# A change to a kernel

A Trainium2 kernel in raw Bass for eight cores. Each change is traced through the code before it is run; then its result is given, and at the end why.

## The inputs

From the reference program:

~~~python
D_MODEL = 1024
BATCH = 8
SEQ = 2048
DEPTH = 2
DEC_BATCH = 128
DEC_SEQ = 8
PAST_LEN = 16384
PAGE_SIZE = 128
LRU_WIDTH = 3 * D_MODEL // 2
LRU_BLOCKS = 8
LRU_BLOCK = LRU_WIDTH // LRU_BLOCKS
LRU_CONV = 4
LRU_C = 8.0
GLA_HEADS = 4
GLA_DK = D_MODEL // (2 * GLA_HEADS)
GLA_DV = D_MODEL // GLA_HEADS
GLA_RANK = 16
GLA_TAU = 16.0
GLA_CHUNK = 64
D_FF = ((8 * D_MODEL // 3 + 127) // 128) * 128
FFN_CONV = 3
NORM_EPS = 1e-6
IN_SIZES = (LRU_WIDTH, LRU_WIDTH, GLA_HEADS * GLA_DK, GLA_HEADS * GLA_DK, GLA_HEADS * GLA_DV,
            GLA_HEADS * GLA_DV, GLA_RANK, D_MODEL, D_MODEL)
N_IN = sum(IN_SIZES)
kernel_name = "hybrid_rglru_gla_convffn_adaln_step"
def setup_inputs(seed: int = 0) -> dict:
    key = jax.random.key(seed)
    ks = iter(jax.random.split(key, 40))
    f32 = jnp.float32
    def nrm(shape, scale=1.0):
        return jax.random.normal(next(ks), shape, f32) * scale
    D = D_MODEL
    a0 = jax.random.uniform(next(ks), (DEPTH, LRU_WIDTH), f32, 0.9, 0.999)
    s = a0 ** (1.0 / LRU_C)
    lam = jnp.log(s) - jnp.log1p(-s)
    return {
        'x_prompt': nrm((BATCH, SEQ, D)),
        'x_sample': nrm((DEC_BATCH, DEC_SEQ, D)),
        'c_prompt': nrm((BATCH, D)),
        'c_sample': nrm((DEC_BATCH, D)),
        'state_lru_h': nrm((DEPTH, DEC_BATCH, LRU_WIDTH)),
        'state_lru_conv': nrm((DEPTH, DEC_BATCH, LRU_CONV - 1, LRU_WIDTH)),
        'state_gla': nrm((DEPTH, DEC_BATCH, GLA_HEADS, GLA_DK, GLA_DV)),
        'state_ffn_conv': nrm((DEPTH, DEC_BATCH, FFN_CONV - 1, D_FF)),
        'ada_w': nrm((DEPTH, D, 6 * D), 0.3 * D ** -0.5),
        'ada_b': nrm((DEPTH, 6 * D), 0.01),
        'norm_mix_g': 1.0 + nrm((DEPTH, D), 0.02),
        'norm_ffn_g': 1.0 + nrm((DEPTH, D), 0.02),
        'w_in': nrm((DEPTH, D, N_IN), D ** -0.5),
        'lru_conv_w': nrm((DEPTH, LRU_CONV, LRU_WIDTH), LRU_CONV ** -0.5),
        'lru_conv_b': nrm((DEPTH, LRU_WIDTH), 0.01),
        'lru_wa': nrm((DEPTH, LRU_BLOCKS, LRU_BLOCK, LRU_BLOCK), LRU_BLOCK ** -0.5),
        'lru_ba': nrm((DEPTH, LRU_WIDTH), 0.01),
        'lru_wx': nrm((DEPTH, LRU_BLOCKS, LRU_BLOCK, LRU_BLOCK), LRU_BLOCK ** -0.5),
        'lru_bx': nrm((DEPTH, LRU_WIDTH), 0.01),
        'lru_lambda': lam,
        'gla_w_lr': nrm((DEPTH, GLA_RANK, GLA_HEADS * GLA_DK), GLA_RANK ** -0.5),
        'gla_b_lr': nrm((DEPTH, GLA_HEADS * GLA_DK), 0.01),
        'gla_norm_g': 1.0 + nrm((DEPTH, GLA_DV), 0.02),
        'w_branch_a': nrm((DEPTH, LRU_WIDTH, D), LRU_WIDTH ** -0.5),
        'w_branch_b': nrm((DEPTH, GLA_HEADS * GLA_DV, D), (GLA_HEADS * GLA_DV) ** -0.5),
        'w_out': nrm((DEPTH, D, D), D ** -0.5),
        'ffn_w_up': nrm((DEPTH, D, 2 * D_FF), D ** -0.5),
        'ffn_conv_w': nrm((DEPTH, FFN_CONV, D_FF), FFN_CONV ** -0.5),
        'ffn_conv_b': nrm((DEPTH, D_FF), 0.01),
        'ffn_w_down': nrm((DEPTH, D_FF, D), D_FF ** -0.5),
        'final_norm_g': 1.0 + nrm((D,), 0.02),
    }
~~~

## The kernel

This version passes the check below. Parts that the changes do not touch are left out, as marked.

~~~python
import numpy as np
from contextlib import ExitStack
import concourse.bass as bass
import concourse.mybir as mybir
from concourse.bass_utils import run_bass_kernel_spmd
F32 = mybir.dt.float32
BF16 = mybir.dt.bfloat16
AF = mybir.ActivationFunctionType
ALU = mybir.AluOpType
MUL, ADD = ALU.mult, ALU.add
NCORES = 8
D = 1024
# ... lines 13 to 18 left out
V_ADAB, V_GMIX, V_GFFN, V_LCW, V_LCB, V_LBA, V_LBX, V_LLAM, V_BLR, V_FCW, V_FCB, V_GFIN, NV = \
    0, 48, 56, 64, 112, 124, 136, 148, 160, 164, 230, 252, 260
GROUPS = [(0, 6, False), (6, 6, False), (12, 4, True)]
NG = len(GROUPS)
NMAX = 768
# ... lines 24 to 27 left out
GN = [768, 768, 640]
# ... lines 29 to 47 left out
    def up(self, *key):
        assert key not in self.now, key
        self.n += self.step
        self.now[key] = self.n
        return self.sem, self.step
    def mark(self, *key):
        self.now[key] = self.n
    def at(self, *key):
        if self.book.final:
            return self.sem, self.known[key]
        return self.sem, self.step
class Ring:
    def __init__(self, tiles):
        self.tiles, self.i, self.free, self.place, self.was = tiles, 0, [None] * len(tiles), {}, {}
    def give(self, key, sig, *done):
        self.give_at(self.i % len(self.tiles), key, sig, *done)
        self.i += 1
    def give_at(self, i, key, sig, *done):
# ... lines 66 to 68 left out
        self.free[i] = (sig, done)
# ... lines 70 to 74 left out
class Banks:
    RANGES = {"X": (0, 1, 2), "L": (3, 4), "G": (5, 6, 7), "H": (3, 5, 6, 7), "all": range(8), "out": range(6), "dn": range(4)}
    def __init__(self, tiles):
        self.tiles, self.free, self.place, self.i = tiles, [None] * len(tiles), {}, {}
    def take(self, name, key, sig, *done):
# ... lines 80 to 82 left out
        return self.take_bank(nums[i % len(nums)], key, sig, *done)
    def take_bank(self, i, key, sig, *done):
        was, self.free[i] = self.free[i], (sig, done)
# ... lines 86 to 106 left out
def program(book):
# ... lines 108 to 112 left out
    dx = [din("x%d" % g, (128, 8, GN[g])) for g in range(NG)]
    dcT = din("cT", (128, 8, 17))
    dvec = din("vec", (2, 128, NV))
# ... lines 116 to 140 left out
    with ExitStack() as ctx:
        def sb(name, shape, dt=F32):
            return ctx.enter_context(nc.sbuf_tensor(name, list(shape), dt))
        def sig(name, step=1):
            return Sig(book, ctx, nc, name, step)
        xTf = sb("xT", (128, 8 * NMAX))
        xT = xTf[:, :].rearrange("p (k n) -> p k n", n=NMAX)
# ... lines 148 to 155 left out
        actT = [U[:, 0:22 * n].rearrange("p (c n) -> p c n", n=n) for n in GN]
        smpT = U[:, 17920:17920 + 1536].bitcast(F32)
        slab_t = [sb("slab%d" % i, (128, 4096), BF16)[:, :] for i in range(5)]
        GF = sb("GF", (128, 16 * WMAX), BF16)
        gf_t = [GF[:, i * 2 * WMAX:(i + 1) * 2 * WMAX].bitcast(F32) for i in range(8)]
        xb_t = [sb("xb%d" % i, (128, WMAX), BF16)[:, :] for i in range(6)]
        kes_t = [sb("kes%d" % i, (128, 512), BF16)[:, :] for i in range(2)]
        atm_t = [sb("atm%d" % i, (128, 512), BF16)[:, :] for i in range(2)]
        ONB = sb("ONB", (128, 3 * 1024), BF16)
        on_t = [ONB[:, i * 1024:(i + 1) * 1024] for i in range(3)]
        QD = [[R2[:, h * n:(h + 1) * n] for h in range(4)] for n in GN]
        KD = [[R2[:, (4 + h) * n:(5 + h) * n] for h in range(4)] for n in GN]
        og1_t, modg_t = GF[:, 0:4096], GF[:, 4096:6144]
        scg_t = [R2[:, i * 2048:(i + 1) * 2048] for i in range(3)]
        l_t = [xTf[:, i * WMAX:(i + 1) * WMAX] for i in range(16)] + \
              [R2[:, 6144 + i * 2 * WMAX:6144 + (i + 1) * 2 * WMAX].bitcast(F32) for i in range(8)]
        kee = sb("kee", (128, 512), BF16)
        km_t = [sb("km%d" % i, (128, 512), BF16)[:, :] for i in range(2)]
        s0f_t = [GF[:, i * 1024:(i + 1) * 1024].bitcast(F32).rearrange("p (s v) -> p s v", v=256) for i in range(4)]
        qdm_t = [GF[:, 4096 + i * 512:4608 + i * 512].rearrange("p (s t) -> p s t", t=32) for i in range(2)]
        os_t = [GF[:, 5120 + i * 512:5632 + i * 512].bitcast(F32) for i in range(2)] + \
               [U[:, 19456 + i * 512:19968 + i * 512].bitcast(F32) for i in range(2)]
        s0b_t = [R2[:, 5120 + i * 512:5120 + (i + 1) * 512].rearrange("p (s v) -> p s v", v=256) for i in range(2)] + \
                [U[:, 20992:21504].rearrange("p (s v) -> p s v", v=256)]
        vec = [sb("vecs%d" % l, (128, NV)) for l in range(2)]
        gn = [sb("gns%d" % l, (128, 256)) for l in range(2)]
        der = [sb("der%d" % l, (128, 52)) for l in range(2)]
        cT = gf_t[1][:, 0:136].rearrange("p (k s) -> p k s", s=17)
        scT = sb("scT", (128, 8, 17), BF16)
        modT = [sb("modT%d" % l, (128, 48, 17)) for l in range(2)]
        A1 = [sb("A1_%d" % l, (128, 8, 17)) for l in range(2)]
        A2 = [sb("A2_%d" % l, (128, 8, 17)) for l in range(2)]
        S32 = [sb("S32_%d" % l, (128, 4, 256)) for l in range(2)]
        Sbf = [sb("Sbf%d" % l, (128, 4, 256), BF16) for l in range(2)]
        HS = [sb("HS%d" % l, (128, 12)) for l in range(2)]
        HH = [[sb("HH%d_%d" % (l, i), (128, 8, 3), BF16) for i in range(2)] for l in range(2)]
        LHo = sb("LHo", (128, 12, 3))
        FHo = sb("FHo", (128, 22, 2))
        identf = gf_t[0][:, 0:128]
        identb = sb("identb", (128, 128), BF16)
        onesb = sb("onesb", (128, 128), BF16)
        maskP = sb("maskP", (128, 128))
        maskS = sb("maskS", (128, 128))
        M16 = sb("M16", (128, 16))
        M4 = sb("M4", (128, 4))
        Rp = sb("Rp", (128, WMAX))
        lrT = sb("lrT", (16, NMAX), BF16)
        wlri = [sb("wlri%d" % l, (128, 8, 16), BF16) for l in range(2)]
        wlr = sb("wlr", (16, 512), BF16)
        lhs_t = smpT[:, 0:192].rearrange("p (c s) -> p c s", s=16)
        lcs_t = smpT[:, 192:768].rearrange("p (c s j) -> p c s j", s=16, j=3)
        ONF = ONB[:, :].bitcast(F32)
        fcs_t = ONF[:, 0:704].rearrange("p (c s j) -> p c s j", s=16, j=2)
        fco_t = ONF[:, 704:1408].rearrange("p (c s j) -> p c s j", s=16, j=2)
        Dt = sb("Dt", (128, 4, 6))
        Ds = sb("Ds", (128, 4, 16))
        hz = sb("hz", (128, 16))
        ssq = sb("ssq", (128, 24))
        junk = sb("junk", (128, 256), BF16)
        warm = sb("warm", (128, 64))
        epsc = sb("epsc", (128, 1))
        banks = Banks([ctx.enter_context(nc.psum_tensor("ps%d" % i, [128, 512], F32))[:, :] for i in range(8)])
        konst = sig("konst")
        in_vec, in_c, in_lri, in_wlr = sig("in_vec", 16), sig("in_c", 16), sig("in_lri", 16), sig("in_wlr", 16)
        in_x = [sig("in_x%d" % k, 16) for k in range(8)]
        re_x = [sig("re_x%d" % k, 16) for k in range(8)]
        st_x, st_y = sig("st_x", 16), sig("st_y", 16)
        in_lc, in_fc = sig("in_lc", 16), sig("in_fc", 16)
        out_lc, out_fc, out_S, out_p = sig("out_lc", 16), sig("out_fc", 16), sig("out_S", 16), sig("out_p", 16)
        landed = [sig("landed%d" % i, 16) for i in range(5)]
        landed_og, landed_mod = sig("landed_og", 16), sig("landed_mod", 16)
        landed_mg = [sig("landed_mg%d" % i, 16) for i in range(3)]
        s0_in = [sig("s0_in%d" % i, 16) for i in range(4)]
        s0_out = [sig("s0_out%d" % i, 16) for i in range(4)]
        set_act, set_dve = sig("set_act"), sig("set_dve")
        mod_pe, mod_dve = sig("mod_pe"), sig("mod_dve")
        nrm_pe, nrm_act, nrm_dve, halo = sig("nrm_pe"), sig("nrm_act"), sig("nrm_dve"), sig("halo")
        gla_pe, gla_act, gla_dve, gla_pool = sig("gla_pe"), sig("gla_act"), sig("gla_dve"), sig("gla_pool")
        lru_pe, lru_act, lru_dve, lru_pool = sig("lru_pe"), sig("lru_act"), sig("lru_dve"), sig("lru_pool")
        mrg_pe, mrg_act, mrg_dve = sig("mrg_pe"), sig("mrg_act"), sig("mrg_dve")
        prj_pe, prj_dve = sig("prj_pe"), sig("prj_dve")
        ffn_pe, ffn_act, ffn_dve = sig("ffn_pe"), sig("ffn_act"), sig("ffn_dve")
        def smp(g):
            return GROUPS[g][2]
        def ntile(g):
            return GROUPS[g][1] + (1 if smp(g) else 0)
        def unit(u):
            return u // 2, u % 2
        TA = [{2: [0], 3: [1], 4: [2], 5: [3], 6: [4], 7: [5]}] * 2 + [{2: [0], 3: [1], 4: [2], 5: [3]}]
        TN = [{4: [0], 5: [1], 6: [2], 7: [3], 8: [4, 5]}] * 2 + [{4: [0], 5: [1], 6: [2], 7: [3], 8: [4]}]
        GATES = [{6: [0], 7: [1]}] * 2 + [{8: [0, 1]}]
        SH = {3: [0], 4: [1], 5: [2], 6: [3]}
        def og_items(g, u):
            if smp(g):
                return [(4 * (u - 2) + cc, b) for cc in range(4) for b in range(2)] if u in (2, 3) else []
            return [(4 * (u % 2) + cc, u // 2 - 1) for cc in range(4)] if 1 < u < 6 else []
        def mods_br(l, g, u):
            if g or u > 5:
                return []
            places = ["", "g", "gDDBB", "g", "gCCEE", "g"]
            h = (8, 10)[l] + sum(len(s) for s in places[:u])
            return [(h + i, x) for i, x in enumerate(places[u])]
        def tiles_at(g, u):
            return TA[g].get(u, [])
        def next_tile(g, u):
            return TA[g].get(u + 1, [])
        def merge_order():
            return [(0, 0), (1, 0), (0, 1), (1, 1)] + [(m, b) for m in range(2, 8) for b in range(2)]
        def heads_s(g, u):
            return SH.get(u, []) if smp(g) else []
        def up_items():
            first = [(f, b) for b in range(2) for f in range(4)]
            return first + [(f, b) for f in range(4, 22) for b in range(2)]
        def dn_order():
            return [(mo, b) for mo in range(5) for b in range(2)] + [(mo, b) for b in range(2) for mo in range(5, 8)]
        def next_norm(l, g):
            return (1, g, 0) if l == 0 else (1, g, 2)
        slabs = Ring([(slab_t[i], landed[i]) for i in range(5)])
        scgs = Ring([(scg_t[i], landed_mg[i]) for i in range(3)])
        modgs = Ring([(modg_t, landed_mod)])
        mod_at = {}
        gfs = Ring(gf_t)
        xbs = Ring(xb_t)
        kess, atms, ons, kms, qdms = Ring(kes_t), Ring(atm_t), Ring(on_t), Ring(km_t), Ring(qdm_t)
        s0fs = Ring([(s0f_t[i], s0_in[i], s0_out[i]) for i in range(4)])
        s0bs = Ring(s0b_t)
        Ts, Ms, Is, Gs, XCs = Ring(l_t[0:4]), Ring(l_t[4:8]), Ring(l_t[8:12]), Ring(l_t[12:16] + l_t[22:23]), Ring(l_t[16:22])
        xps = Ring([l_t[23][:, 0:192], l_t[23][:, 192:384]])
        def place_norm(l, g, which, order=None, blocks=range(2)):
# ... lines 285 to 398 left out
            for j in range(12):
                for (lm, h) in mods_at("ffn", l, g, j, 12):
                    scgs.give(("mod", lm, h), mod_pe, lm, h)
                    mod_at[(lm, h)] = (scgs, ("mod", lm, h), 0)
            if l == 0:
                place_norm(1, g, 0, dn_order())
            else:
                if g + 1 < NG:
                    place_norm(0, g + 1, 0)
                place_norm(1, g, 2, dn_order())
        for g in range(NG):
            for l in range(2):
                place(l, g)
        def proj(e, out, wv, col0, src, c0, w, kc=8):
            for k in range(kc):
                mm = e.matmul(out[:, :w], lhsT=wv[:, k, col0:col0 + 128], rhs=src[:, k, c0:c0 + w], start=k == 0, stop=k == kc - 1)
            return mm
        def slab(name, l, g):
            if name == "og1" and not smp(g):
                return og1_t, landed_og.at(l, g)
            t, land = slabs.of(name, l, g)
            return t, land.at(name, l, g)
        def pool_setup(e):
            e.memset(identf, 1.0).then_inc(*konst.up("i0"))
            e.wait_ge(*konst.at("i0"))
            e.affine_select(out=identf, in_=identf, pattern=[[1, 128]], compare_op=ALU.is_equal,
                            fill=0.0, base=0, channel_multiplier=-1).then_inc(*konst.up("i1"))
            e.memset(onesb[:], 1.0).then_inc(*konst.up("ones"))
            e.memset(maskP[:], 1.0).then_inc(*konst.up("p0"))
            e.memset(maskS[:], 1.0).then_inc(*konst.up("s0"))
            e.memset(M16[:], 1.0).then_inc(*konst.up("m0"))
            e.memset(Rp[:], 1.0).then_inc(*konst.up("rp0"))
            e.memset(epsc[:], EPS).then_inc(*konst.up("eps"))
            e.wait_ge(*konst.at("eps"))
            e.tensor_copy(out=identb[:], in_=identf).then_inc(*konst.up("ib"))
            e.affine_select(out=maskP[:], in_=maskP[:], pattern=[[1, 128]], compare_op=ALU.is_ge,
                            fill=0.0, base=0, channel_multiplier=-1).then_inc(*konst.up("p1"))
            mS3 = v3(maskS[:], 8)
            e.affine_select(out=mS3, in_=mS3, pattern=[[-8, 16], [0, 8]], compare_op=ALU.is_ge,
                            fill=0.0, base=0, channel_multiplier=1).then_inc(*konst.up("s1"))
            e.affine_select(out=M16[:], in_=M16[:], pattern=[[-8, 16]], compare_op=ALU.is_ge,
                            fill=0.0, base=0, channel_multiplier=1).then_inc(*konst.up("m1"))
            e.memset(v3(Rp[:], 128)[:, :, 0:1], 0.0).then_inc(*konst.up("rp1"))
            e.wait_ge(*konst.at("m1"))
            e.affine_select(out=mS3, in_=mS3, pattern=[[8, 16], [0, 8]], compare_op=ALU.is_ge,
                            fill=0.0, base=7, channel_multiplier=-1).then_inc(*konst.up("s2"))
            e.affine_select(out=M16[:], in_=M16[:], pattern=[[8, 16]], compare_op=ALU.is_ge,
                            fill=0.0, base=7, channel_multiplier=-1).then_inc(*konst.up("m2"))
            e.wait_ge(*konst.at("m2"))
            e.tensor_tensor(out=M4[:], in0=M16[:, 0:4], in1=M16[:, 4:8], op=ADD).then_inc(*konst.up("q1"))
            e.wait_ge(*konst.at("q1"))
            e.tensor_tensor(out=M4[:], in0=M4[:], in1=M16[:, 8:12], op=ADD).then_inc(*konst.up("q2"))
            e.wait_ge(*konst.at("q2"))
            e.tensor_tensor(out=M4[:], in0=M4[:], in1=M16[:, 12:16], op=ADD).then_inc(*konst.up("q3"))
            e.affine_select(out=mS3, in_=mS3, pattern=[[8, 16], [1, 8]], compare_op=ALU.is_ge,
                            fill=0.0, base=0, channel_multiplier=-1).then_inc(*konst.up("s3"))
            for l in range(2):
                e.memset(S32[l][:], 0.0).then_inc(*konst.up("S", l))
                e.memset(Sbf[l][:], 0.0).then_inc(*konst.up("Sb", l))
                e.memset(HS[l][:], 0.0).then_inc(*konst.up("HS", l))
                for i in range(2):
                    e.memset(HH[l][i][:], 0.0).then_inc(*konst.up("HH", l, i))
# ... lines 461 to 483 stand in the diff
                e.tensor_scalar(out=der[l][:, 12:24], in0=der[l][:, 0:12], scalar1=-8.0, scalar2=None, op0=MUL).then_inc(*set_dve.up("m8", l))
                e.tensor_scalar(out=der[l][:, 24:28], in0=vec[l][:, V_BLR:V_BLR + 4], scalar1=-1.0, scalar2=None, op0=MUL)
                e.tensor_scalar(out=der[l][:, 28:40], in0=vec[l][:, V_LBA:V_LBA + 12], scalar1=0.5, scalar2=None, op0=MUL)
                e.tensor_scalar(out=der[l][:, 40:52], in0=vec[l][:, V_LBX:V_LBX + 12], scalar1=0.5, scalar2=None, op0=MUL)
                e.wait_ge(*set_dve.at("m8", l))
                e.tensor_scalar(out=der[l][:, 0:12], in0=der[l][:, 0:12], scalar1=-4.0, scalar2=None, op0=MUL).then_inc(*set_dve.up("der", l))
        def pool_slab(e, name, l, g, src, n):
            t, land = slabs.of(name, l, g)
            wait_if(e, slabs.before(name, l, g))
            e.dma_start(out=t[:, 0:n], in_=src).then_inc(*land.up(name, l, g))
        def pool_mod_first(e):
            for h in (4, 5, 6, 7, 0, 1, 2, 3):
                pool_mod(e, 0, h)
        def pool_mod(e, l, h):
            ring, key, half = mod_at[(l, h)]
            t, land = ring.of(*key)
            if half == 0:
                wait_if(e, ring.before(*key))
            e.dma_start(out=t[:, 2048 * half:2048 * half + 2048], in_=dada[l, h]).then_inc(*land.up("mod", l, h))
        def pe_mod(e, l, h, name="all"):
            pe_mods(e, l, [h], name)
        def pe_mods(e, l, hs, name):
            if hs[0] == 4 and l == 0:
                e.wait_ge(*set_act.at("sc"))
            ps, was = banks.take(name, ("mods", l, hs[0]), mod_dve, l, hs[-1])
            wait_if(e, was)
            for i, h in enumerate(hs):
                ring, key, half = mod_at[(l, h)]
                t, land = ring.of(*key)
                e.wait_ge(*land.at("mod", l, key[2] if ring is not slabs else key[2] + 1))
                wv = slab_k(t[:, 2048 * half:2048 * half + 2048], 8, 256)
                pv = ps[:, 34 * i:34 * i + 34].rearrange("p (m s) -> p m s", s=17)
                mod_in[(l, h)] = pv, hs[-1]
                for mi in range(2):
                    for k in range(8):
                        mm = e.matmul(pv[:, mi, :], lhsT=wv[:, k, mi * 128:(mi + 1) * 128], rhs=scT[:, k, :], start=k == 0, stop=k == 7)
                mm.then_inc(*mod_pe.up(l, h))
        mod_in = {}
        def dve_mod(e, l, h):
            pv, last = mod_in[(l, h)]
            e.wait_ge(*mod_pe.at(l, last))
            e.tensor_tensor(out=modT[l][:, 2 * h:2 * h + 2, :], in0=pv, in1=bc3(vec[l][:, V_ADAB + 2 * h:V_ADAB + 2 * h + 2], 17),
                            op=ADD).then_inc(*mod_dve.up(l, h, "whole"))
            if 8 <= h < 12:
                e.wait_ge(*mod_dve.at(l, h, "whole"))
                e.tensor_scalar(out=modT[l][:, 2 * h:2 * h + 2, :], in0=modT[l][:, 2 * h:2 * h + 2, :], scalar1=0.5, scalar2=None,
                                op0=MUL).then_inc(*mod_dve.up(l, h))
            else:
                mod_dve.mark(l, h)
            if h in (7, 19):
                i = 0 if h == 7 else 1
                At, sc_off, gcol = ((A1[l], 8, V_GMIX), (A2[l], 32, V_GFFN))[i]
                e.wait_ge(*mod_dve.at(l, h))
                e.tensor_scalar(out=At[:], in0=modT[l][:, sc_off:sc_off + 8, :], scalar1=1.0, scalar2=None, op0=ADD).then_inc(*mod_dve.up(l, "one", i))
                e.wait_ge(*mod_dve.at(l, "one", i))
                e.tensor_tensor(out=At[:], in0=At[:], in1=bc3(vec[l][:, gcol:gcol + 8], 17), op=MUL).then_inc(*mod_dve.up(l, "fin", i))
        def sp_x(e, g):
            for k in range(8):
                if k == 0:
# ... lines 543 to 548 stand in the diff
                t, land = slabs.of("mod", 0, 2)
                e.wait_ge(*land.at("mod", 0, 3))
            for k in range(8):
                e.dma_start(out=xT[:, k, c0:c0 + w], in_=dx[0][:, k, c0:c0 + w]).then_inc(*in_x[k].up(0, b))
        def sp_store_x(e, g):
            for (mo, b) in dn_order():
                c0, w = BLOCKS[g][b][0:2]
                e.wait_ge(*prj_dve.at(0, g, "dn", mo, b))
                e.dma_start(out=xsc[g][:, mo, c0:c0 + w], in_=xT[:, mo, c0:c0 + w]).then_inc(*st_x.up(g, mo, b))
        def sp_reload_x(e, l, g):
            e.wait_ge(*lru_dve.at(l, g, "yA", 7, 2))
            if l == 1:
                e.wait_ge(*st_x.at(g, 7, 1))
            for k in range(8):
                e.wait_ge(*mrg_dve.at(l, g, "add", max(k - 1, 0), 1))
                e.dma_start(out=xT[:, k, 0:GN[g]], in_=(dx if l == 0 else xsc)[g][:, k, :]).then_inc(*re_x[k].up(l, g))
        def sp_store_y(e, g):
            for b in range(2):
                c0, w = BLOCKS[g][b][0:2]
                for k in range(8):
                    e.wait_ge(*nrm_dve.at(1, g, 2, "y", b, k))
                    e.dma_start(out=oy[g][:, k, c0:c0 + w], in_=xT[:, k, c0:c0 + w]).then_inc(*st_y.up(g, b, k))
        def x_of(l, which, g):
            return x2T if (l, which) == (0, 0) and g > 0 else xT
        def x_ready(l, g, which, k, b):
            if which == 1:
                return prj_dve.at(l, g, "out", k, b)
            if which == 0 and l == 0:
                return in_x[k].at(g, b)
            return prj_dve.at(0 if which == 0 else 1, g, "dn", k, b)
        def pe_ss(e, l, g, which, b, k, bank):
            w = BLOCKS[g][b][1]
            if k == 0:
                done = (nrm_dve, l, g, 2, "y", b, 7) if which == 2 else (nrm_dve, l, g, which, "free", b)
                ss, was = banks.take_bank(bank, ("ss", l, g, which, b), *done)
                wait_if(e, was)
            ss = banks.of("ss", l, g, which, b)
            e.wait_ge(*nrm_act.at(l, g, which, "sq", b, k))
            e.matmul(ss[:, :w], lhsT=onesb[:], rhs=xbs.of("sq", l, g, which, b, k)[:, :w], start=k == 0, stop=k == 7).then_inc(*nrm_pe.up(l, g, which, b, k))
        def act_sq(e, l, g, which, b, k):
            c0, w = BLOCKS[g][b][0:2]
            wait_if(e, xbs.before("sq", l, g, which, b, k))
            e.wait_ge(*x_ready(l, g, which, k, b))
            e.activation(out=xbs.of("sq", l, g, which, b, k)[:, :w], in_=x_of(l, which, g)[:, k, c0:c0 + w],
                         func=AF.Square).then_inc(*nrm_act.up(l, g, which, "sq", b, k))
        def act_rs(e, l, g, which, b):
            w = BLOCKS[g][b][1]
            ss = banks.of("ss", l, g, which, b)
            e.wait_ge(*nrm_pe.at(l, g, which, b, 7))
            e.activation(out=ss[:, :w], in_=ss[:, :w], func=AF.Ln, scale=1.0 / D, bias=epsc[:, 0:1]).then_inc(*nrm_act.up(l, g, which, "ln", b))
            e.wait_ge(*nrm_act.at(l, g, which, "ln", b))
            e.activation(out=ss[:, :w], in_=ss[:, :w], func=AF.Exp, scale=-0.5).then_inc(*nrm_act.up(l, g, which, "rs", b))
        def dve_t(e, l, g, which, b, k):
            At = (A1, A2)[which][l]
            c0, w, pw, sw = BLOCKS[g][b]
            rs = banks.of("ss", l, g, which, b)
            if k == 0:
                if g == 0:
                    e.wait_ge(*mod_dve.at(l, "fin", which))
                e.wait_ge(*nrm_act.at(l, g, which, "rs", b))
            wait_if(e, gfs.before("t", l, g, which, b, k))
            t = e.scalar_tensor_tensor(out=gfs.of("t", l, g, which, b, k)[:, :pw], in0=x_of(l, which, g)[:, k, c0:c0 + pw], scalar=At[:, k, 0:1],
                                       in1=rs[:, :pw], op0=MUL, op1=MUL)
            t.then_inc(*nrm_dve.up(l, g, which, "t", b, k))
            if k == 7:
                if not sw:
                    nrm_dve.mark(l, g, which, "free", b)
                    return
                for k2 in range(8):
                    tmp = gfs.of("ts", l, g, which, k2)
                    t3 = v3(tmp[:, :sw], 8)
                    wait_if(e, gfs.before("ts", l, g, which, k2))
                    op = e.tensor_tensor(out=tmp[:, :sw], in0=x_of(l, which, g)[:, k2, c0 + pw:c0 + w], in1=rs[:, pw:w], op=MUL)
                    op.then_inc(*nrm_dve.up(l, g, which, "ts", k2))
                    if k2 == 7:
                        nrm_dve.mark(l, g, which, "free", b)
                    e.wait_ge(*nrm_dve.at(l, g, which, "ts", k2))
                    e.tensor_tensor(out=t3, in0=t3, in1=bc3(At[:, k2, 1:17], 8), op=MUL).then_inc(*nrm_dve.up(l, g, which, "ta", k2))
                    e.wait_ge(*nrm_dve.at(l, g, which, "ta", k2))
                    e.tensor_tensor(out=v3(hT[:, k2, 3 + c0 + pw:3 + c0 + w], 8), in0=t3, in1=bc3(modT[l][:, 24 * which + k2, 1:17], 8),
                                    op=ADD).then_inc(*nrm_dve.up(l, g, which, "hs", k2))
        def act_h(e, l, g, which, b, k):
            c0, w, pw, sw = BLOCKS[g][b]
            pl, pg, pw_ = (l, g, 0) if which == 1 else (0, g, 1) if l == 1 else (1, g - 1, 1)
            if (b, k) == (1, 0) and 0 <= pg < NG - 1:
                e.wait_ge(*halo.at(pl, pg, pw_, "out"))
            e.wait_ge(*nrm_dve.at(l, g, which, "t", b, k))
            if (l, g, which) == (0, 0, 0):
                e.wait_ge(*mod_dve.at(0, k // 2))
            e.activation(out=hT[:, k, 3 + c0:3 + c0 + pw], in_=gfs.of("t", l, g, which, b, k)[:, :pw], func=AF.Identity,
                         bias=modT[l][:, 24 * which + k, 0:1]).then_inc(*nrm_act.up(l, g, which, "h", b, k))
        def h_ready(e, l, g, which, b):
            e.wait_ge(*nrm_act.at(l, g, which, "h", b, 7))
            if BLOCKS[g][b][3]:
# ... lines 643 to 645 left out
        def dve_y(e, g, b, k):
# ... lines 647 to 650 left out
            xs = xT[:, k, c0:c0 + w]
            e.scalar_tensor_tensor(out=xs, in0=xs, scalar=vec[1][:, V_GFIN + k:V_GFIN + k + 1], in1=rs[:, :w],
                                   op0=MUL, op1=MUL).then_inc(*nrm_dve.up(1, g, 2, "y", b, k))
        def pool_halo(e, l, g, which, *old_done):
# ... lines 655 to 659 left out
            else:
                e.wait_ge(*konst.at("HH", l, which))
# ... lines 662 to 708 left out
        def act_lg(e, l, g, b, h):
# ... lines 710 to 713 left out
            e.activation(out=e1[:, :w], in_=banks.of("lg", l, g, b, h)[:, :w], func=AF.Exp, scale=-1.0, bias=der[l][:, 24 + h:25 + h]).then_inc(*gla_act.up(l, g, "e1", b, h))
# ... lines 715 to 794 left out
        def act_og(e, l, g, items):
            for (c, b) in items:
                c0, w = BLOCKS[g][b][0:2]
                e.wait_ge(*gla_pe.at(l, g, "og", c, b))
                e.activation(out=yBT[g][:, c, c0:c0 + w], in_=banks.of("og", l, g, c, b)[:, :w],
                             func=AF.Silu).then_inc(*gla_act.up(l, g, "og", c, b))
# ... lines 801 to 823 left out
            e.tensor_tensor(out=v3(atms.of(l, g, t)[:, :], 128), in0=v3(banks.of("at", l, g, t), 128), in1=bcm(m[:], 4),
                            op=MUL).then_inc(*gla_dve.up(l, g, "atm", t))
# ... lines 826 to 902 left out
                e.scalar_tensor_tensor(out=on[:, h * 256:(h + 1) * 256], in0=O, scalar=ssq[:, po + 8 + h:po + 9 + h], in1=gn[l][:], op0=MUL, op1=MUL).then_inc(*gla_dve.up(l, g, "on", t, h))
# ... lines 904 to 1049 left out
        def dve_conv(e, l, g, u, chunks=range(3)):
            g3, b = unit(u)
            c0, w, pw, sw = BLOCKS[g][b]
            cw = vec[l][:, V_LCW:V_LCW + 48]
            for ci in chunks:
# ... lines 1055 to 1061 left out
                e.tensor_scalar(out=xc[:, :w], in0=ps[:, 3:3 + w], scalar1=cw[:, 36 + c:37 + c], scalar2=vec[l][:, V_LCB + c:V_LCB + c + 1],
# ... lines 1063 to 1095 left out
        def act_tanh(e, l, g, u):
            g3, b = unit(u)
            w = BLOCKS[g][b][1]
            dr = der[l]
# ... lines 1100 to 1106 left out
        def act_exps(e, l, g, u, after=None):
            g3, b = unit(u)
            w = BLOCKS[g][b][1]
            dr = der[l]
# ... lines 1111 to 1385 left out
        def pe_G(e, l, g, m, name="all"):
# ... lines 1387 to 1407 left out
        def pe_merge(e, l, g):
# ... lines 1409 to 1412 left out
            for (m, b) in merge_order():
# ... lines 1414 to 1417 left out
                PA, was = banks.take("all", ("A", l, g, m, b), mrg_dve, l, g, "A", m, b)
# ... lines 1419 to 1425 left out
                PB, was = banks.take("all", ("B", l, g, m, b), mrg_dve, l, g, "B", m, b)
# ... lines 1427 to 1466 left out
        def dve_resid(e, l, g, name, mo, b, gate_off):
# ... lines 1468 to 1472 left out
            xs = xT[:, mo, c0:c0 + pw]
            op = e.scalar_tensor_tensor(out=xs, in0=ps[:, :pw], scalar=modT[l][:, gate_off + mo, 0:1], in1=xs, op0=MUL, op1=ADD)
            if sw:
                tmp = kes_t[mo % 2][:, 0:2 * sw].bitcast(F32)
                xs = xT[:, mo, c0 + pw:c0 + w]
# ... lines 1478 to 1549 left out
        def pe_up(e, l, g):
            for i, (f, b) in enumerate(up_items()):
# ... lines 1552 to 1558 left out
                UG, was = banks.take("all", ("ug", l, g, f, b), ffn_dve, l, g, "taps", f, b)
                wait_if(e, was)
                proj(e, UG, tiled_view(t, 0, ci, 8), 0, hT, c0 + 1, w + 2).then_inc(*ffn_pe.up(l, g, "ug", f, b))
                UV, was = banks.take("all", ("uv", l, g, f, b), ffn_dve, l, g, "act", f, b)
# ... lines 1563 to 1567 left out
        def act_up(e, l, g):
            items = up_items()
            for i in range(len(items) + 1):
                if i < len(items):
# ... lines 1572 to 1577 left out
                    e.activation(out=cv[:, :w], in_=ps[:, 2:2 + w], func=AF.Identity, scale=vec[l][:, V_FCW + 44 + f:V_FCW + 45 + f],
                                 bias=vec[l][:, V_FCB + f:V_FCB + f + 1]).then_inc(*ffn_act.up(l, g, "tap", f, b))
# ... lines 1580 to 1588 left out
                if i > 0:
# ... lines 1590 to 1593 left out
                    e.activation(out=cv[:, :w], in_=cv[:, :w], func=AF.Silu).then_inc(*ffn_act.up(l, g, "silu", f, b))
        def dve_up(e, l, g):
            items = up_items()
            cw = vec[l][:, V_FCW:V_FCW + 66]
# ... lines 1598 to 1674 left out
                for b in range(2):
                    act_sq(e, *nn, b, mo)
                if ahead and mo < 4:
                    for i in range(4):
                        act_h(e, 0, g + 1, 0, mo // 2, 4 * (mo % 2) + i)
            for mo in range(5, 8):
                act_sq(e, *nn, 0, mo)
            act_sq(e, *nn, 1, 5)
            act_rs(e, *nn, 0)
            if l == 0:
                for k in range(4):
                    act_h(e, *nn, 0, k)
            act_sq(e, *nn, 1, 6)
            if l == 0:
                for k in range(4, 8):
                    act_h(e, *nn, 0, k)
            act_sq(e, *nn, 1, 7)
        def dve_dn(e, l, g):
            ahead = l == 1 and g + 1 < NG
            for mo in range(5):
                for b in range(2):
                    dve_resid(e, l, g, "dn", mo, b, 40)
                if ahead and mo < 4:
                    for i in range(4):
                        dve_t(e, 0, g + 1, 0, mo // 2, 4 * (mo % 2) + i)
                if mo < 3:
                    for (lm, h) in mods_at("ffn", l, g, 9 + mo, 12):
                        dve_mod(e, lm, h)
            for mo in range(5, 8):
                dve_resid(e, l, g, "dn", mo, 0, 40)
            dve_resid(e, l, g, "dn", 5, 1, 40)
            for i in range(2):
                for k in range(4):
                    if l == 0:
                        dve_t(e, 1, g, 0, 0, 4 * i + k)
                    else:
                        dve_y(e, g, 0, 4 * i + k)
                dve_resid(e, l, g, "dn", 6 + i, 1, 40)
        def sp_ffn_in(e, l, g):
            if smp(g):
                e.wait_ge(*gla_pe.at(l, g, "yt", ntile(g) - 1))
                e.dma_start(out=ONF[:, 0:704], in_=dfc[l].rearrange("p c s j -> p (c s j)")).then_inc(*in_fc.up(l))
        def sp_ffn_out(e, l, g):
            if smp(g):
                e.wait_ge(*ffn_act.at(l, g, "fc", 21))
                e.dma_start(out=ofcs[l], in_=fco_t).then_inc(*out_fc.up(l))
                e.wait_ge(*ffn_dve.at(l, g, "taps", 21, 1))
                e.dma_start(out=ofcp[l], in_=FHo[:]).then_inc(*out_p.up("fc", l))
        def run_pe(e):
            e.wait_ge(*konst.at("all"))
            for h in (4, 5, 6, 7):
                pe_mod(e, 0, h)
            for k in range(8):
                pe_ss(e, 0, 0, 0, 0, k, 4)
            for h in (0, 1, 2, 3):
                pe_mod(e, 0, h)
            for g in range(NG):
                for l in range(2):
                    pe_branches(e, l, g)
                    pe_merge(e, l, g)
                    pe_out(e, l, g)
                    pe_up(e, l, g)
# ... lines 1737 to 1748 stand in the diff
                    act_merge(e, l, g)
                    act_out(e, l, g)
                    act_up(e, l, g)
# ... lines 1752 to 1764 stand in the diff
                    dve_merge(e, l, g)
                    dve_out(e, l, g)
                    dve_up(e, l, g)
                    dve_dn(e, l, g)
            for k in range(8):
                dve_y(e, NG - 1, 1, k)
        def pool_rs(e, g):
            if smp(g):
                e.wait_ge(*gla_dve.at(1, g - 1, "cum", 1, 3))
                e.memset(Rp[:, 256:384], 1.0).then_inc(*halo.up("R1"))
                e.wait_ge(*halo.at("R1"))
                e.memset(v3(Rp[:, 256:384], 8)[:, :, 0:1], 0.0).then_inc(*halo.up("Rs"))
        def pool_wlr(e, l, g):
            if (l, g) != (0, 0):
                pl, pg = (0, g) if l == 1 else (1, g - 1)
                e.wait_ge(*gla_pe.at(pl, pg, "lg", 1, 3))
            e.dma_start(out=wlr[:], in_=dwlr[l]).then_inc(*in_wlr.up(l, g))
        def run_pool(e):
            pool_setup(e)
            pool_mod_first(e)
            for l in range(2):
                e.dma_start(out=wlri[l][:], in_=dwlri[l].rearrange("p (k n) -> p k n", n=16)).then_inc(*in_lri.up(l))
            pool_wlr(e, 0, 0)
            pool_halo(e, 0, 0, 0)
            for name, src, n in (("xl0", dwxl[0, 0], 3968), ("q", dwqv[0, 0], 4096), ("k", dwqv[0, 1], 4096),
                                 ("gl0", dwgl[0, 0], 3968), ("v0", dwqv[0, 2], 4096)):
                pool_slab(e, name, 0, 0, src, n)
            pool_halo_keep(e, 0, 0, 0)
            for g in range(NG):
                for l in range(2):
                    pool_branches(e, l, g)
                    pool_merge(e, l, g)
                    if (l, g) != (1, NG - 1):
                        pool_wlr(e, *((1, g) if l == 0 else (0, g + 1)))
                    if l == 1 and g + 1 < NG:
# ... lines 1800 to 1805 stand in the diff
            for g in range(NG):
                for l in range(2):
                    if smp(g):
                        if l == 1:
                            e.wait_ge(*out_lc.at("c", 0))
                        else:
                            e.wait_ge(*prj_pe.at(1, g - 1, "out", 7, 1))
                        e.dma_start(out=smpT[:, 0:192], in_=dlh[l].rearrange("p c s -> p (c s)")).then_inc(*in_lc.up("lh", l))
                        e.dma_start(out=smpT[:, 192:768], in_=dlc[l].rearrange("p c s j -> p (c s j)")).then_inc(*in_lc.up("lc", l))
                        sp_sample(e, l, g)
                    sp_reload_x(e, l, g)
                    sp_branches_out(e, l, g)
                    sp_ffn_in(e, l, g)
                    if l == 1 and g + 1 < NG:
                        sp_x(e, g + 1)
                    sp_ffn_out(e, l, g)
                    if l == 0:
                        sp_store_x(e, g)
                sp_store_y(e, g)
            e.wait_ge(*st_y.at(NG - 1, 1, 7))
            for q in range(4, 8):
                for l in range(2):
                    e.wait_ge(*s0fs.of(l, 3, q)[2].at(l, 3, q))
            e.wait_ge(*out_lc.at("c", 1))
            e.wait_ge(*out_fc.at(1))
            e.wait_ge(*out_S.at(1, 3))
            e.wait_ge(*out_p.at("fc", 1))
        block = ctx.enter_context(nc.Block())
        @block.tensor
        def _(e):
            run_pe(e)
        @block.scalar
        def _(e):
            run_act(e)
        @block.vector
        def _(e):
            run_dve(e)
        @block.gpsimd
        def _(e):
            run_pool(e)
        @block.sync
        def _(e):
            run_sp(e)
    return nc
def build_nc():
    book = Book()
    program(book)
    book.final = True
    return program(book)
_CACHE = {}
def _fm(a, nchunks):
    a = np.asarray(a)
    lead = a.shape[:-1]
    a = a.reshape(lead + (nchunks, 128))
    nd = a.ndim
    perm = (nd - 1, nd - 2) + tuple(range(nd - 2))
    return np.ascontiguousarray(a.transpose(perm))
def kernel(x_prompt, x_sample, c_prompt, c_sample, state_lru_h, state_lru_conv, state_gla, state_ffn_conv,
           ada_w, ada_b, norm_mix_g, norm_ffn_g, w_in, lru_conv_w, lru_conv_b, lru_wa, lru_ba, lru_wx, lru_bx,
           lru_lambda, gla_w_lr, gla_b_lr, gla_norm_g, w_branch_a, w_branch_b, w_out, ffn_w_up, ffn_conv_w,
           ffn_conv_b, ffn_w_down, final_norm_g):
    f32 = np.float32
# ... lines 1868 to 1870 left out
    vec = np.zeros((2, 128, NV), f32)
    for l in range(2):
        vec[l, :, V_ADAB:V_ADAB + 48] = np.asarray(ada_b[l], f32).reshape(48, 128).T
        vec[l, :, V_GMIX:V_GMIX + 8] = np.asarray(norm_mix_g[l], f32).reshape(8, 128).T
        vec[l, :, V_GFFN:V_GFFN + 8] = np.asarray(norm_ffn_g[l], f32).reshape(8, 128).T
        vec[l, :, V_LCW:V_LCW + 48] = np.asarray(lru_conv_w[l], f32).reshape(4, 12, 128).transpose(2, 0, 1).reshape(128, 48)
        vec[l, :, V_LCB:V_LCB + 12] = np.asarray(lru_conv_b[l], f32).reshape(12, 128).T
        vec[l, :, V_LBA:V_LBA + 12] = np.asarray(lru_ba[l], f32).reshape(12, 128).T
        vec[l, :, V_LBX:V_LBX + 12] = np.asarray(lru_bx[l], f32).reshape(12, 128).T
        vec[l, :, V_LLAM:V_LLAM + 12] = np.asarray(lru_lambda[l], f32).reshape(12, 128).T
        vec[l, :, V_BLR:V_BLR + 4] = np.asarray(gla_b_lr[l], f32).reshape(4, 128).T
        vec[l, :, V_FCW:V_FCW + 66] = np.asarray(ffn_conv_w[l], f32).reshape(3, 22, 128).transpose(2, 0, 1).reshape(128, 66)
        vec[l, :, V_FCB:V_FCB + 22] = np.asarray(ffn_conv_b[l], f32).reshape(22, 128).T
        vec[l, :, V_GFIN:V_GFIN + 8] = np.asarray(final_norm_g, f32).reshape(8, 128).T
# ... lines 1885 to 1910 left out
    up = retile(ffn_w_up).reshape(2, 22, 2, 128, 1024).transpose(0, 1, 3, 2, 4)
# ... lines 1912 to 1914 left out
    shared = {
        "vec": vec, "gn": gnb,
# ... lines 1917 to 1930 left out
    for c in range(NCORES):
# ... lines 1932 to 1941 left out
        m["cT"] = _fm(call, 8)
# ... lines 1943 to 1977 left out
~~~

## The check

Each version is built for the chip and then run in the instruction-level simulator with its race detector on. The run must end, and the outputs must be finite and agree with the reference within bounds. A version can fail by a data race, a semaphore race, a deadlock, NaN or inf, wrong values, a read of memory that it has not written, or a refusal by the build. The simulator fills memory that was never written with NaN and refuses most reads of bytes that still belong to an earlier tile. The race detector takes semaphore waits and drains, with what follows from them, as order. Queue order serves between TensorE's matmuls and transposes, except in the row-tile case below; on another engine it does not order a compute instruction's write after an earlier compute instruction's read, whatever the distance. It also counts as data races, when nothing orders them, two engines on one PSUM bank and 32-partition quadrant, reads included; two matmuls from different row tiles of one tiling mode into one bank and quadrant; and two Pool instructions in which different Q7 cores both read or both write the same 16 partitions, the cores being counted from each operand's start partition. A wait on an engine's compute instruction covers its earlier compute instructions. Most reads of SBUF or PSUM bytes last written under another tensor's name are refused, padding included.

## Change 1, to the kernel above

~~~diff
--- before.py
+++ after.py
@@ -461,23 +461,22 @@
             e.wait_ge(*konst.at("HH", 1, 1))
             e.memset(warm[:], 0.0).then_inc(*konst.up("all"))
         def sp_setup(e):
-            e.dma_start(out=cT, in_=dcT).then_inc(*in_c.up("c"))
             for l in range(2):
-                e.dma_start(out=vec[l][:], in_=dvec[l]).then_inc(*in_vec.up("vec", l))
+                if l == 1:
+                    e.dma_start(out=vec[l][:], in_=dvec[l]).then_inc(*in_vec.up("vec", l))
                 e.dma_start(out=gn[l][:], in_=dgn[l]).then_inc(*in_vec.up("gn", l))
+        def act_c(e):
+            e.wait_ge(*konst.at("all"))
+            e.wait_ge(*in_c.at("vec"))
+            e.activation(out=scT[:], in_=cT, func=AF.Silu).then_inc(*set_act.up("sc"))
         def act_setup(e):
-            e.wait_ge(*konst.at("all"))
-            e.wait_ge(*in_c.at("c"))
-            e.activation(out=scT[:], in_=cT, func=AF.Silu).then_inc(*set_act.up("sc"))
             e.wait_ge(*in_vec.at("gn", 1))
             for l in range(2):
                 e.activation(out=der[l][:, 0:12], in_=vec[l][:, V_LLAM:V_LLAM + 12], func=AF.Exp, scale=-1.0).then_inc(*set_act.up("exp", l))
             for l in range(2):
                 e.wait_ge(*set_act.at("exp", l))
                 e.activation(out=der[l][:, 0:12], in_=der[l][:, 0:12], func=AF.Ln, bias=1.0).then_inc(*set_act.up("ln", l))
-            e.wait_ge(*set_dve.at("der", 1))
         def dve_setup(e):
-            e.wait_ge(*konst.at("all"))
             e.wait_ge(*in_vec.at("gn", 1))
             for l in range(2):
                 e.wait_ge(*set_act.at("ln", l))
@@ -543,6 +542,9 @@
                     e.wait_ge(*prj_pe.at(1, g - 1, "out", 7, 1))
                 e.dma_start(out=x2T[:, k, 0:GN[g]], in_=dx[g][:, k, :]).then_inc(*in_x[k].up(g, 0))
                 in_x[k].mark(g, 1)
+        def sp_c(e):
+            e.dma_start(out=cT, in_=dcT).then_inc(*in_c.up("c"))
+            e.dma_start(out=vec[0][:], in_=dvec[0]).then_inc(*in_c.up("vec"))
         def sp_x_first(e, b):
             c0, w = BLOCKS[0][b][0:2]
             if b == 1:
@@ -1737,12 +1739,14 @@
                     pe_dn(e, l, g)
             pe_ss(e, 1, NG - 1, 2, 1, 7, 4)
         def run_act(e):
-            act_setup(e)
+            act_c(e)
             for k in range(8):
                 act_sq(e, 0, 0, 0, 0, k)
             act_rs(e, 0, 0, 0, 0)
+            act_setup(e)
             for k in range(8):
                 act_h(e, 0, 0, 0, 0, k)
+            e.wait_ge(*set_dve.at("der", 1))
             for g in range(NG):
                 for l in range(2):
                     act_branches(e, l, g)
@@ -1752,13 +1756,15 @@
                     act_dn(e, l, g)
             act_rs(e, 1, NG - 1, 2, 1)
         def run_dve(e):
-            dve_setup(e)
+            e.wait_ge(*konst.at("all"))
+            e.wait_ge(*in_c.at("vec"))
             for h in (4, 5, 6, 7):
                 dve_mod(e, 0, h)
             for k in range(8):
                 dve_t(e, 0, 0, 0, 0, k)
             for h in (0, 1, 2, 3):
                 dve_mod(e, 0, h)
+            dve_setup(e)
             for g in range(NG):
                 for l in range(2):
                     dve_branches(e, l, g)
@@ -1800,6 +1806,7 @@
                         pool_rs(e, g + 1)
                     pool_ffn(e, l, g)
         def run_sp(e):
+            sp_c(e)
             sp_x_first(e, 0)
             sp_setup(e)
             sp_x_first(e, 1)
~~~

### Trace

1. Hunks in order.
- `sp_setup`: drops the `cT` load and the `vec[0]` load. `in_vec` now carries gn0, vec1, gn1.
- `act_c` (new): waits on `konst` "all" and `in_c` "vec", then Silu of `cT` into `scT`, raising `set_act` "sc".
- `act_setup`: loses the konst wait, the `in_c` wait, the Silu and the wait on `set_dve` "der".
- `dve_setup`: loses the konst wait.
- `sp_c` (new): DMAs into `cT` and `vec[0]`, both on `in_c`.
- `run_act`: `act_c` first; `act_setup` after `act_rs`; the "der" wait after the `act_h` loop.
- `run_dve`: konst and `in_c` waits first; `dve_setup` after `dve_mod` 0..3.
- `run_sp`: `sp_c` first.

2. `in_c` values. "c" = 16 and "vec" = 32. Can two DMAs in flight on one semaphore meet a wait early? The Trainium skill, DMA: Bandwidth & Descriptors, warns that a partial count on a shared semaphore can be filled by another DMA. Both printed waits are `in_c.at("vec")` = 32, the full total, so both transfers have landed.

3. `in_vec` values. gn0 = 16, vec1 = 32, gn1 = 48 (previously 64). Both setups wait on `in_vec.at("gn", 1)` = 48, again the total. The key ("vec", 0) is gone. No printed wait uses it, and omitted code is not assumed to.

4. Overlay of `cT`. It is `gf_t[1][:, 0:136]`, and `identf` is `gf_t[0][:, 0:128]`. These are disjoint slices of `GF`, so the earlier DMA does not meet Pool's memset. `dve_t` later writes `gfs` tiles over both. It follows `mod_dve.at(l, "fin", which)` ← `mod_pe` (0,7) ← `set_act.at("sc")` in `pe_mods` ← the Silu read of `cT`. Pool's read of `identf` is covered by the konst wait at the head of `run_dve`.

5. Readers of `vec[0]`. `dve_mod` reads `V_ADAB` and `V_GMIX` after `in_c` ≥ 32 on VectorE. On ScalarE, `act_setup` reads `V_LLAM` after the same wait in `act_c`. `epsc` in `act_rs` is behind the konst wait in `act_c`.

6. Readers of `vec[1]` and `gn`. In the prologue `dve_mod(e, 0, h)` and `dve_t(e, 0, ...)` use only layer 0. `dve_setup` waits for `in_vec` ≥ 48 before the `for g` loop. ScalarE waits for the same value in `act_setup`. No read precedes its load.

7. `set_act` counts are sc = 1, exp0 = 2, exp1 = 3, ln0 = 4, ln1 = 5, all raised by ScalarE in the same order as before. `set_dve` gives m8,0 = 1, der,0 = 2, m8,1 = 3, der,1 = 4. Each has a single producer.

8. Is there a cycle? Each engine in order:
- PE: mods 4..7 (need sc and slabs), `pe_ss` k = 0..7 (need sq k), mods 0..3.
- ACT: sc, sq 0..7, rs (needs `nrm_pe` 7), setup (needs `in_vec` 48), h k = 0..7.
- DVE: mods 4..7, t 0..7 (need rs), mods 0..3, setup (needs ln).

`act_h` k = 0 needs t0 and `mod_dve` (0,0); k = 7 needs t7 and `mod_dve` (0,3). All of these precede `dve_setup`. `dve_setup` needs "ln", which ACT raises before its first `act_h`. The "der" wait on ACT comes after h7, and DVE reaches "der" without needing any h.

9. Can `gfs.before("t", ...)` in the prologue wait on an `act_h` while that `act_h` waits on a later `dve_mod`? The ring has 8 tiles for k = 0..7. The placement lines are left out. The relative order t → mods 0..3 on DVE and rs → h on ACT is untouched by the diff. The new element before h is `act_setup`, which depends only on `in_vec` and ACT's own exps.

10. SP: `sp_c`, `sp_x_first(0)` and `sp_setup` have no printed wait, so `in_vec` reaches 48 unconditionally. `sp_x_first(1)` waits for the landing of mod (0,3), a Pool DMA whose slab wait reaches at most earlier PE mods. Those need sc and slabs.

11. PSUM. `act_rs` works on bank 4 ("ss"). Formerly ACT waited for "der" before sq, and DVE ran setup first. Those waits ordered only `der` and the inputs. The mod banks are guarded by `banks.take` with `wait_if(e, was)`. `take_bank(4, ...)` waits on its earlier holder. `dve_t` reads bank 4 after `nrm_act` "rs", and the moved `act_setup` touches SBUF only.

12. `der`. ACT writes columns 0:12 (Exp, then Ln after the "exp" wait). DVE reads them after `set_act.at("ln", l)` and rewrites them after "m8". ACT's readers (`act_lg` bias 24:28, `act_tanh`, `act_exps`) sit in the `for g` loop, after `set_dve.at("der", 1)` = 4. That is the last `dve_setup` instruction and covers the unsignalled writes to 24:52. Any DVE reader of `der` in the omitted branch code cannot be traced.

13. Weighing. No fault follows from the printed lines. The riskiest new access is the delayed `der` write against ScalarE's reads, closed by `e.wait_ge(*set_dve.at("der", 1))` before the loop. The shared `in_c` is waited on only at 32. The forecast is a pass.

Verdict before the run: it passes the check (chance of passing: 88 in 100).

### Result

The version failed with a semaphore race.

~~~text
SemaphoreRace: SP (I-39580) increments semaphore 105:in_x0 from 16 to 32 and is not ordered after Activation (I-21624)'s wait for it >= 16, which can be met by SP (I-39568) (incremented it to 16) and also by this update: on hardware the wait may pass after either.
~~~

## Trying a fix

The message concerns `in_x0`: `sp_x_first(e, 0)` brings it to 16, `sp_x_first(e, 1)` to 32, and ScalarE's first `act_sq` waits for 16. Before the second load SP waits only for the landing of mod (0,3), a Pool DMA that depends on neither the first x load nor ScalarE. So either increment could meet the wait. Putting `act_c` in place of `act_setup` in `run_act` set it off: `act_sq` no longer stands behind "gn" and "der", where likely both loads had already been counted. Step 10 looked at that landing only for a deadlock. It is enough that the second increment is ordered after the wait or after the increments that it counted. An SP wait for each chunk's first load gives the latter, for all eight `in_x` semaphores, and keeps the early start.

~~~diff
--- before.py
+++ after.py
@@ -552,4 +552,6 @@
                 e.wait_ge(*land.at("mod", 0, 3))
             for k in range(8):
+                if b == 1:
+                    e.wait_ge(*in_x[k].at(0, 0))
                 e.dma_start(out=xT[:, k, c0:c0 + w], in_=dx[0][:, k, c0:c0 + w]).then_inc(*in_x[k].up(0, b))
         def sp_store_x(e, g):
~~~

SP issues each block 1 load only after that chunk's `in_x` has reached 16, so the rise to 32 follows the increments that `act_sq` counts. The block 0 loads wait for nothing, so no cycle arises, and no count changes. `in_c` and `in_vec` are waited on only at their totals, 32 and 48. What remains is a fault in left-out code that the old early "der" wait ordered, which the first race may have hidden; a pass is likely. Chance of passing: 86 in 100.

The patched version passed the check.

The run confirms that ordering block 1's increments behind the counted ones ends the race; it was not run on a chip. The patch cures the fault. Each block 1 load is now issued after its chunk's block 0 load has landed, and the early start stays. "where likely both loads had already been counted" is a guess about run order, which no run tested: the old `in_vec` wait names DMAs issued after block 0 but before block 1. That the landing of mod (0,3) depends on neither the first x load nor ScalarE rests in part on the left-out slab placement; the message shows that it did not order block 1's increment after ScalarE's wait.

## Why change 1 failed

An increment that a wait for at least a count did not count is safe when ordered after the wait or after the increments that it counted. Block 1's had neither.

In the earlier kernel `e.wait_ge(*in_vec.at("gn", 1))` stood before `act_sq`, and SP issues those DMAs after block 0. That wait likely settled block 0's count beforehand. The Trainium skill, DMA: Bandwidth & Descriptors, denies FIFO completion per issuing engine in general. It does say that the semaphore increment lands after earlier writes from the same DMA engine, and that a 128-partition tile uses all 16. The remaining `in_c` wait names DMAs issued before block 0, so it settles nothing about `in_x`.

A chip could be harmed (not run). The same page says that a later DMA's early completions can fill the count, which would leave `xT` partitions stale for `act_sq`.

The trace in hindsight. No step visited `in_x`. Step 2 applied the shared-semaphore test to `in_c` and step 3 to `in_vec`, but `act_sq`, now behind `act_c` alone, waits for a partial count on further semaphores. Step 10 never asked what `in_x[k].up(0, b)` for block 1 does to a wait for block 0.

Step 11 dismissed the moved waits with "Those waits ordered only `der` and the inputs", without checking what SP had issued ahead of them. The printed `run_sp` order shows it: `sp_c`, `sp_x_first(e, 0)`, `sp_setup`, `sp_x_first(e, 1)`. Step 6 noted the moved `in_vec` wait only for `vec[1]` and `gn`. The counts in steps 2, 3 and 7 recount correctly. Step 13's "No fault follows from the printed lines" was false.

To carry over. When a wait is moved later on an engine, list every wait that now runs ahead of it. For each semaphore among them that is raised more than once, check whether the awaited value is partial and whether anything still orders the later increment after that wait or after the increments that it counts.
